# A change to a kernel

A Trainium2 kernel in Tile. Each change is traced through the code before it is run; then its result is given, and at the end why.

## The inputs

From the reference program:

~~~python
D_MODEL = 1024
BATCH = 1
SEQ = 256
DEPTH = 2
CHUNK = 64
N_A_LAYERS = DEPTH // 2
N_B_LAYERS = DEPTH - N_A_LAYERS
N_DENSE_FFN = (DEPTH + 1) // 2
N_MOE_FFN = DEPTH // 2
DEEPNORM_ALPHA = (2.0 * DEPTH) ** 0.25
DEEPNORM_BETA = (8.0 * DEPTH) ** -0.25
LN_EPS = 1e-5
RET_HEADS = 4
RET_QK_DIM = D_MODEL // RET_HEADS
RET_V_WIDTH = 2 * D_MODEL
RET_V_DIM = RET_V_WIDTH // RET_HEADS
RET_IN_WIDTH = 2 * D_MODEL + 2 * RET_V_WIDTH
ROPE_BASE = 10000.0
SB_HEADS = 16
SB_HEAD_DIM = D_MODEL // SB_HEADS
SB_QBLOCK = 128
D_FF = 2816
N_EXPERTS = 8
TOP_K = 2
D_EXPERT = 3584
kernel_name = "retention_stickbreaking_yoco_moe_deepnorm"
_drawn_inputs = setup_inputs
def setup_inputs(seed: int = 0) -> dict:
    key = jax.random.key(seed)
    ks = jax.random.split(key, 20)
    f32 = jnp.float32
    beta = DEEPNORM_BETA
    def nrm(k, shape, fan_in, gain=1.0):
        return jax.random.normal(k, shape, f32) * (fan_in ** -0.5) * gain
    x = jax.random.normal(ks[0], (BATCH, SEQ, D_MODEL), f32)
    ret_w_in = jnp.concatenate([
        nrm(ks[1], (N_A_LAYERS, D_MODEL, 2 * D_MODEL), D_MODEL),
        nrm(ks[2], (N_A_LAYERS, D_MODEL, RET_V_WIDTH), D_MODEL, beta),
        nrm(ks[3], (N_A_LAYERS, D_MODEL, RET_V_WIDTH), D_MODEL),
    ], axis=-1)
    ret_w_out = nrm(ks[4], (N_A_LAYERS, RET_V_WIDTH, D_MODEL), RET_V_WIDTH, beta)
    sb_w_kv = jnp.concatenate([
        nrm(ks[5], (D_MODEL, D_MODEL), D_MODEL),
        nrm(ks[6], (D_MODEL, D_MODEL), D_MODEL, beta),
    ], axis=-1)
    sb_w_q = nrm(ks[7], (N_B_LAYERS, D_MODEL, D_MODEL), D_MODEL)
    sb_w_out = nrm(ks[8], (N_B_LAYERS, D_MODEL, D_MODEL), D_MODEL, beta)
    ln_mix_g = 1.0 + 0.02 * jax.random.normal(ks[9], (DEPTH, D_MODEL), f32)
    ln_mix_b = 0.02 * jax.random.normal(ks[10], (DEPTH, D_MODEL), f32)
    ln_ffn_g = 1.0 + 0.02 * jax.random.normal(ks[11], (DEPTH, D_MODEL), f32)
    ln_ffn_b = 0.02 * jax.random.normal(ks[12], (DEPTH, D_MODEL), f32)
    ffn_w_in = nrm(ks[13], (N_DENSE_FFN, D_MODEL, 2 * D_FF), D_MODEL, beta)
    ffn_w_out = nrm(ks[14], (N_DENSE_FFN, D_FF, D_MODEL), D_FF, beta)
    moe_w_router = nrm(ks[15], (N_MOE_FFN, D_MODEL, N_EXPERTS), D_MODEL)
    moe_w_in = nrm(ks[16], (N_MOE_FFN, N_EXPERTS, D_MODEL, 2 * D_EXPERT), D_MODEL, beta)
    moe_w_out = nrm(ks[17], (N_MOE_FFN, N_EXPERTS, D_EXPERT, D_MODEL), D_EXPERT, beta)
    return {"x": x, "ret_w_in": ret_w_in, "ret_w_out": ret_w_out, "sb_w_kv": sb_w_kv,
            "sb_w_q": sb_w_q, "sb_w_out": sb_w_out, "ln_mix_g": ln_mix_g, "ln_mix_b": ln_mix_b,
            "ln_ffn_g": ln_ffn_g, "ln_ffn_b": ln_ffn_b, "ffn_w_in": ffn_w_in, "ffn_w_out": ffn_w_out,
            "moe_w_router": moe_w_router, "moe_w_in": moe_w_in, "moe_w_out": moe_w_out}
def setup_inputs(seed=0):
    import zlib
    import numpy as np
    out = dict(_drawn_inputs(seed))
    spreads = {}
    factors = {}
    for name, (base, spread) in spreads.items():
        noise = np.random.default_rng([zlib.crc32(name.encode()), seed]).standard_normal(out[name].shape)
        drawn = base * np.exp(spread * noise) if base else spread * noise
        out[name] = __import__('jax').numpy.asarray(drawn.astype(out[name].dtype))
    for name, factor in factors.items():
        out[name] = (out[name] * factor).astype(out[name].dtype)
    return out
~~~

## The kernel

This version passes the check below. Parts that the changes do not touch are left out, as marked.

~~~python
import math
from contextlib import ExitStack
import numpy as np
import concourse.bass as bass
import concourse.tile as tile
from concourse import mybir
from concourse.bass import ds
from concourse._compat import with_exitstack
F32 = mybir.dt.float32
FR = mybir.dt.float32r
BF = mybir.dt.bfloat16
I32 = mybir.dt.int32
AF = mybir.ActivationFunctionType
OP = mybir.AluOpType
AX = mybir.AxisListType
PSUM = bass.MemoryType.PSUM
PE = mybir.EngineType.PE
SP = mybir.EngineType.SP
ENGINES = [getattr(mybir.EngineType, e) for e in ("Activation", "DVE", "PE", "Pool", "SP")]
P = 128
S = 256
D = 1024
KD = D // P
ALPHA = 4.0 ** 0.25
EPS = 1e-5
RH = 4
DFF = 2816
NE = 8
DE = 3584
NB = 3
CAP = 32 * NB
UNITS = ((0, 2048), (2048, 1536))
SBH = 16
NEG = -1e30
CH = 2048
RAW_BASE = 6
WARM = (6, 2, 1)
RAW_MID = 6
RAW_END = 3
HL_BASE = 4
HL_EXTRA = 4
C_U = 0
C_ONE = 128
C_NU = 256
C_NO = 384
C_MASK = 512
C_W = 640
C_LT = 640
C_IOTA = 768
C_ID = 896
C_ALL = 1024
R_COS = 0
R_SIN = 256
R_DEC = 512
R_W = 512 + RH * 384
# ... lines 56 to 82 left out
def bcast_half(row, n):
    return bass.AP(tensor=row.tensor, offset=row.offset + n * 512, ap=[[0, P], [1, 512]])
class Slots:
    def __init__(self, pool, free, tag="raw"):
        self.pool, self.free, self.tag = pool, free, tag
class Stream:
    def __init__(self, raws, turn, split):
        self.raws, self.turn, self.split = raws, turn, split
        self.limit = 99
        self.loads, self.views, self.left, self.plain = [], [], [], []
        self.quarters, self.parts = [], []
        self.loaded = self.emitted = self.taken = self.finished = 0
    def add(self, load, cut, plain=False):
        self.quarters += [(len(self.loads), c) for c in cut]
        self.loads.append(load)
        self.views.append(None)
        self.left.append(len(cut))
        self.plain.append(plain)
    def pump(self):
        while self.loaded < len(self.loads):
            p = next((p for p in self.raws if p.free > 0), None)
            if p is None:
                return
            p.free -= 1
            self.views[self.loaded] = (self.loads[self.loaded](p), p)
            self.loaded += 1
    def slot(self):
        return self.turn[self.emitted % len(self.turn)]
    def used(self, c):
        self.left[c] -= 1
        if self.left[c] == 0:
            self.views[c][1].free += 1
            self.views[c] = None
            self.pump()
    def next_split(self):
        c, cut = self.quarters[self.emitted]
        v = cut(self.views[c][0])
        if self.plain[c]:
            self.parts.append((v, None))
            self.emitted += 1
            return
        q = self.slot()
        q.free -= 1
        self.parts.append((self.split(q, v), q))
        self.emitted += 1
        self.used(c)
    def ahead(self, limit=None):
        if limit is not None:
            self.limit = limit
        while (self.emitted < len(self.quarters) and self.emitted - self.finished < self.limit
               and not self.plain[self.quarters[self.emitted][0]] and self.slot().free > 0):
            self.next_split()
    def take(self, n=1):
        while self.emitted < self.taken + n:
            self.next_split()
        out = [p[0] for p in self.parts[self.taken:self.taken + n]]
        self.taken += n
        return out
    def done(self):
        q = self.parts[self.finished][1]
        if q is None:
            self.used(self.quarters[self.finished][0])
        else:
            q.free += 1
        self.parts[self.finished] = None
        self.finished += 1
        self.ahead()
@with_exitstack
def trunk_kernel(ctx, tc, x, ret_w_in, ret_w_out, sb_w_kv, sb_w_q, sb_w_out, ln_mix_g, ln_mix_b,
# ... lines 152 to 155 left out
    consts = ctx.enter_context(tc.tile_pool(name="consts", bufs=1))
    raws = ctx.enter_context(tc.tile_pool(name="raws", bufs=RAW_BASE))
    hls = ctx.enter_context(tc.tile_pool(name="hls", bufs=HL_BASE))
    res = ctx.enter_context(tc.tile_pool(name="res", bufs=1))
    small = ctx.enter_context(tc.tile_pool(name="small", bufs=2))
    psw = ctx.enter_context(tc.tile_pool(name="psw", bufs=8, space=PSUM))
    cnt = [0]
    def nm(s):
        cnt[0] += 1
        return f"{s}{cnt[0]}"
    def wtile(name="pw"):
        return psw.tile([P, 512], F32, tag="pw", name=nm(name))
    def chunk(s, shape, src, cuts, pieces=1, after=None, between=None, plain=False,
              rows="(k p) f -> p k f"):
        def load(slots):
            r = slots.pool.tile([P, CH], F32, tag=slots.tag, name=nm("raw"))[:, :shape[0] * shape[1]]
            v = r.rearrange("p (k f) -> p k f", k=shape[0])
            for i, c in enumerate(cuts if pieces == 2 else [lambda v: v]):
                if i == 1 and between is not None:
                    between()
                for at, ap in src:
                    ap = ap() if callable(ap) else ap
                    nc.sync.dma_start(c(v[at]), c(ap.rearrange(rows, p=P)))
            if after is not None:
                after()
            return v
        s.add(load, cuts, plain)
    every = slice(None)
    def by_k(s, parts, after=None, between=None, **kw):
        cuts = [lambda v, i=i: v[:, 2 * i:2 * i + 2, :] for i in range(2)]
        for i in range(2):
            src, o = [], 0
            for ap, c0, n in parts:
                src.append(((every, every, slice(o, o + n)), ap[i * 512:(i + 1) * 512, c0:c0 + n]))
                o += n
            chunk(s, (4, 512), src, cuts, after=after and (lambda i=i: after(i)),
                  between=between and (lambda i=i: between(i)), **kw)
    def by_block(s, parts, **kw):
        src, o = [], 0
        for ap, c0, n in parts:
            src.append(((every, every, slice(o, o + n)), ap[:, c0:c0 + n]))
            o += n
        chunk(s, (8, 256), src, [lambda v, i=i: v[:, :, i * P:(i + 1) * P] for i in range(2)], **kw)
    def by_row(s, ap, r0, n, **kw):
        for r in range(r0, r0 + n, 256):
            chunk(s, (2, D), [((every, every, every), ap[r:r + 256, :])],
                  [lambda v, i=i: v[:, i:i + 1, :] for i in range(2)], **kw)
    def by_k_plain(s, ap, c0, n):
        for k in range(KD):
            chunk(s, (1, n), [((every, every, every), lambda k=k: ap()[k * P:(k + 1) * P, c0:c0 + n])],
                  [lambda v: v[:, 0, :]], plain=True)
    def by_row_plain(s, ap, r0, n):
        for r in range(r0, r0 + n, 256):
            chunk(s, (2, D), [((every, every, every), lambda r=r: ap()[r:r + 256, :])],
                  [lambda v, i=i: v[:, i, :] for i in range(2)], plain=True, rows="(p k) f -> p k f")
    def split(slots, v):
        a = v.shape[1]
        w = slots.pool.tile([P, CH], FR, tag=slots.tag, name=nm("w"))
        hv = w[:, :1024].rearrange("p (a b) -> p a b", a=a)
        lv = w[:, 1024:].rearrange("p (a b) -> p a b", a=a)
        nc.scalar.copy(hv, v)
        nc.vector.tensor_sub(lv, v, hv.bitcast(F32))
        return hv, lv
    base = Slots(hls, HL_BASE, "w")
    st = Stream([Slots(raws, RAW_BASE)], [base], split)
# ... lines 221 to 224 left out
    def add_v(h, **kw):
        by_k(st, [(w_in, 2 * D + h * 512, 512)], **kw)
    def add_g(h, **kw):
        by_k(st, [(w_in, 4 * D + h * 512, 512)], **kw)
    def add_qk(h, after=None):
        by_block(st, [(w_in, h * 256, 256)])
        by_block(st, [(w_in, D + h * 256, 256)], after=after)
    def add_w(h):
        by_row(st, w_o, h * 512, 512)
    def load_rot():
        nc.sync.dma_start(rot, const_r[:, :R_DEC])
    def load_dec(h):
        nc.sync.dma_start(dec[h], const_r[:, R_DEC + h * 384:R_DEC + (h + 1) * 384])
    def load_consts():
        for h in range(1, RH):
            load_dec(h)
        nc.sync.dma_start(iota1, const_a[:, C_IOTA:C_IOTA + 128])
        nc.sync.dma_start(ca, const_a[:, :C_W])
        nc.sync.dma_start(wr, moe_w_router[0].rearrange("(k p) e -> p k e", p=P))
        nc.sync.dma_start(rc[:, 1, :], const_a[:, C_LT:C_LT + 64])
        for i, row in enumerate((ln_mix_g[1], ln_mix_b[1])):
            nc.sync.dma_start(gbr[i * KD:(i + 1) * KD, :], row.rearrange("(k p) -> k p", p=P))
    def load_x(n, ts=(0, 1)):
        for t in ts:
            nc.sync.dma_start(xs[t][:, half(n)], x[0, t * P:(t + 1) * P, half(n)])
    by_k(st, [(w_in, 2 * D, 512)], pieces=2, after=lambda i: load_x(1) if i == 0 else None,
         between=lambda i: load_x(0, (1,)) if i == 0 else None)
    add_qk(0, after=load_rot)
    for h in range(RH):
        add_g(h, after=(lambda i: i and load_dec(0), lambda i: i and load_consts(), None, None)[h])
# ... lines 255 to 261 left out
    FFN = [(5 * 512, 256)] + [(j * 512, 512) for j in range(5)]
# ... lines 263 to 272 left out
    def add_kq(c):
        for o in range(c * 256, c * 256 + 256, P):
            by_block(st, [(wkv, o, P), (wq, o, P)])
    def add_sv(c):
        by_k(st, [(wkv, D + c * 512, 512)])
# ... lines 278 to 288 left out
            def of(w, e=e, dyn=dyn):
                return w[ds(which[e], 1)].rearrange("o a f -> (o a) f") if dyn else w[e]
# ... lines 291 to 299 left out
    def split_psum(p, h, lo):
        nc.scalar.copy(h, p)
        nc.vector.tensor_sub(lo, p, h.bitcast(F32))
    def mm3(o, sh, sl, mh, ml, first, last):
        nc.tensor.matmul(o, sl, mh, start=first, stop=False)
        nc.tensor.matmul(o, sh, mh, start=False, stop=False)
        nc.tensor.matmul(o, sh, ml, start=False, stop=last)
    def tok_part(hl, i, t, dst):
        h, lo = hl
        for kk in range(2):
            k = 2 * i + kk
            mm3(dst, xT_h[:, k, t * P:(t + 1) * P], xT_l[:, k, t * P:(t + 1) * P],
                h[:, kk, :], lo[:, kk, :], k == 0, k == KD - 1)
    def gemm_tok(dst, post):
        for i in range(4):
            hl = st.take()[0]
            for t in range(2):
                tok_part(hl, i, t, dst[t])
                if i == 3:
                    post(t)
            st.done()
    def gemm_feat(o, post=None):
        h, lo = st.take()[0]
        for k in range(KD):
            nc.tensor.matmul(o, lo[:, k, :], xT_h[:, k, :], start=(k == 0), stop=False)
            nc.tensor.matmul(o, h[:, k, :], xT_h[:, k, :], start=False, stop=False)
            nc.tensor.matmul(o, h[:, k, :], xT_l[:, k, :], start=False, stop=(k == KD - 1))
        if post is not None:
            post()
        st.done()
    def out_mm(hl, k, a, acc, t, n, first, last):
        h, lo = hl
        mm3(acc[n], a[0][:, k, t * P:(t + 1) * P], a[1][:, k, t * P:(t + 1) * P],
            h[:, 0, n * 512:(n + 1) * 512], lo[:, 0, n * 512:(n + 1) * 512], first, last)
    def gemm_out(nk, a, accs, first, mid=None):
        for k in range(nk):
            hl = st.take()[0]
            for t in range(2):
                for n in range(2):
                    out_mm(hl, k, a, accs[t], t, n, first and k == 0, False)
            if mid is not None and k in mid:
                mid[k]()
            st.done()
    def new_acc(name):
        return [[wtile(name) for _ in range(2)] for _ in range(2)]
    def keep_warm(n, s, m):
        p = wtile("warm")
        for _ in range(n):
            nc.tensor.matmul(p, s, m, start=True, stop=True)
    def trans4(src, k0, nk):
        p = wtile("pt")
        pv = p.rearrange("p (k n) -> p k n", k=4)
        for k in range(nk):
            nc.tensor.transpose(pv[:, k, :], src[:, (k0 + k) * P:(k0 + k + 1) * P], ident)
        return pv[:, :nk, :]
    def transpose_x(t, js=(0, 1)):
        pv = [trans4(xs[t], j * 4, 4) for j in js]
        for j, p in zip(js, pv):
            split_psum(p, xT_h[:, j * 4:j * 4 + 4, t * P:(t + 1) * P], xT_l[:, j * 4:j * 4 + 4, t * P:(t + 1) * P])
    def split_T(src, dh, dl, t):
        nk = src.shape[1] // P
        split_psum(trans4(src, 0, nk), dh[:, :nk, t * P:(t + 1) * P], dl[:, :nk, t * P:(t + 1) * P])
    def load_gb(g_row, b_row, pool):
        gb = []
        for i, row in enumerate((g_row, b_row)):
            gb.append([pool.tile([P, 512], F32, tag=f"t{2 * i + n}", name=nm("ln")) for n in range(2)])
            for n in range(2):
                nc.gpsimd.dma_start(gb[i][n], bcast_half(row, n))
        return gb
    def rstd_of(stats, mv=None, rs=None):
        if mv is None:
            mv = small.tile([P, 2], F32, tag="mv", name=nm("mv"))
            rs = small.tile([P, 1], F32, tag="rs", name=nm("rs"))
        nc.vector.bn_aggr(mv, stats)
        nc.gpsimd.tensor_scalar(rs, mv[:, 1:2], EPS, None, OP.add)
        nc.gpsimd.tensor_tensor(rs, rs, neghalf, OP.pow)
        return mv, rs
    def half(n):
        return slice(n * 512, (n + 1) * 512)
    class Norm:
        def __init__(self, t, gb, x=None):
            self.x, self.gb = xs[t] if x is None else x, gb
            self.st = small.tile([P, 2, 6], F32, tag="st", name=nm("st")) if gb else None
            self.mv = self.rs = self.nmr = None
        def sum(self, n, f):
            xv = self.x[:, half(n)]
            nc.vector.scalar_tensor_tensor(xv, xv, ALPHA, f, OP.mult, OP.add)
            self.stats(n)
        def stats(self, n, cols=None):
            nc.vector.bn_stats(self.st[:, n, :], self.x[:, cols or half(n)])
        def rstd(self, act=False):
            self.mv, self.rs = rstd_of(self.st, self.mv, self.rs)
            if act:
                if self.nmr is None:
                    self.nmr = small.tile([P, 1], F32, tag="nmr", name=nm("nmr"))
                nc.gpsimd.tensor_scalar(self.nmr, self.mv[:, 0:1], self.rs, -1.0, OP.mult, OP.mult)
        def centre(self, n):
            xv = self.x[:, half(n)]
            nc.vector.scalar_tensor_tensor(xv, xv, self.mv[:, 0:1], self.gb[0][n], OP.subtract, OP.mult)
        def scale(self, n):
            xv = self.x[:, half(n)]
            nc.vector.scalar_tensor_tensor(xv, xv, self.rs, self.gb[1][n], OP.mult, OP.add)
        def normalise(self, *ns):
            for n in ns:
                xv = self.x[:, half(n)]
                nc.scalar.activation(xv, xv, AF.Identity, bias=self.nmr, scale=self.rs)
        def affine(self, n, mul, add):
            xv = self.x[:, half(n)]
            mul.tensor_mul(xv, xv, self.gb[0][n])
            add.tensor_add(xv, xv, self.gb[1][n])
    def finish(groups, accs, gb, dst, last=False):
        norm = [Norm(t, gb) for t in range(2)]
        hls_ = [st.take(4) for _ in groups]
        if last:
            st.turn = [base]
        def part(i, t, n, k):
            out_mm(hls_[i][k], k, groups[i], accs[t], t, n, False, i == 1 and k == 3)
        for i, n in ((0, 0), (0, 1), (1, 0), (1, 1)):
            for k in range(4):
                part(i, 0, n, k)
            if i == 1:
                norm[0].sum(n, accs[0][n])
        norm[0].rstd()
        for f in (norm[0].centre, norm[0].scale):
            for n in range(2):
                f(n)
# ... lines 426 to 451 left out
    ident = consts.tile([P, P], F32, name="ident")
    iota1 = consts.tile([P, P], F32, name="iota1")
    nc.sync.dma_start(ident, const_a[:, C_ID:C_ID + 128])
    p1 = consts.tile([P, 2, NE], F32, name="p1")
    nmax = consts.tile([P, 1], I32, name="nmax")
    over = consts.tile([P, NE], I32, name="over")
    neghalf = consts.tile([P, 1], F32, name="neghalf")
    nc.gpsimd.memset(neghalf, -0.5)
    ones = consts.tile([P, 32], F32, name="ones")
    nc.gpsimd.memset(ones, 1.0)
    rc = consts.tile([P, 4, 64], F32, tag="g", name="rc")
# ... lines 463 to 465 left out
    p2, gates = [rc[:, 3, 16 * i:16 * i + 16].rearrange("p (t e) -> p t e", t=2) for i in range(2)]
    p1o, gates_o = [rc[:, 2, 16 * i:16 * i + 16].rearrange("p (t e) -> p t e", t=2) for i in range(2)]
    over_o, which_t = [rc[:, 2, 32 + 8 * i:40 + 8 * i].bitcast(I32) for i in range(2)]
    gbw = consts.tile([P, 2, NE], F32, name="gbw")
    xs = [res.tile([P, D], F32, name=f"x{t}") for t in range(2)]
    xtp = ctx.enter_context(tc.tile_pool(name="xtp", bufs=1))
    xT_h = xtp.tile([P, KD, S], FR, name="xT_h", tag="xT_h")
    xT_l = xtp.tile([P, KD, S], FR, name="xT_l", tag="xT_l")
    att = ExitStack()
    ap = att.enter_context(tc.tile_pool(name="attc", bufs=1, side="right"))
    neg_u = ap.tile([P, P], FR, name="neg_u")
    neg_o = ap.tile([P, P], FR, name="neg_o")
    idb = ap.tile([P, P], BF, name="idb")
    mkb = ap.tile([P, P], BF, name="mkb")
    dense = ExitStack()
    hls2 = dense.enter_context(tc.tile_pool(name="hls2", bufs=HL_EXTRA, side="right"))
    extra = Slots(hls2, HL_EXTRA, "w")
    i = (n_ffn - 8) % 8
    st.turn = [base if (q - i) % 8 < 4 else extra for q in range(8)]
    with tc.tile_pool(name="ret", bufs=1, side="right") as rp, tc.tile_pool(name="ret2", bufs=2, side="right") as rp2:
        rot = rp.tile([P, R_DEC], F32, name="rot")
        dec = [rp.tile([P, 384], F32, name=f"dec{h}") for h in range(RH)]
        ca = rp.tile([P, C_W], F32, name="ca")
        gbr = rp.tile([2 * KD, P], F32, name="gbr")
        wm = rp.tile([P, 512], BF, name="wm")
# ... lines 491 to 497 left out
        def do_qk(h, mid=None):
            r = []
            for i in range(2):
                dst = wtile("pq").rearrange("p (b n) -> p b n", b=2)
                def rope():
                    a = rp.tile([P, 2, S], F32, tag="ra", name=nm("ra"))
                    b = rp.tile([P, 2, S], F32, tag="rb", name=nm("rb"))
                    nc.vector.tensor_mul(a, dst, cos)
                    nc.vector.tensor_mul(b, dst, sin)
                    o = rp.tile([P, 2, S], F32, tag=f"rot{i}", name=nm("rot"))
                    nc.gpsimd.tensor_sub(o[:, 0, :], a[:, 0, :], b[:, 1, :])
                    nc.gpsimd.tensor_add(o[:, 1, :], a[:, 1, :], b[:, 0, :])
                    r.append(o)
# ... lines 511 to 515 left out
        def do_s(h):
            r = qk[h]
            s = rp.tile([P, 512], F32, tag="ra", name=nm("st"))[:, :384]
# ... lines 519 to 525 left out
            sh = rp.tile([P, 384], FR, tag="sh", name=nm("sh"))
            sl = rp.tile([P, 384], FR, tag="sl", name=nm("sl"))
            split_psum(s, sh, sl)
            qk[h] = sh, sl
        def new_v(h):
            vv[h] = [rp2.tile([P, 2, 512], FR, tag=tag, name=nm(tag)) for tag in ("vh", "vl")]
        def keep_v(h, t, p):
            split_psum(p, vv[h][0][:, t, :], vv[h][1][:, t, :])
        def do_v(h):
            dst = [wtile("pv") for _ in range(2)]
            new_v(h)
            gemm_tok(dst, lambda t: keep_v(h, t, dst[t]))
# ... lines 538 to 560 left out
        def do_g(h):
            dst = [wtile("pg") for _ in range(2)]
            gg[h] = gs = rp.tile([P, 2, 512], F32, tag="g", name=nm("g"))
            gemm_tok(dst, lambda t: nc.scalar.activation(gs[:, t, :], dst[t], AF.Silu))
        def do_o(h):
# ... lines 566 to 568 left out
                po = wtile("po")
# ... lines 570 to 573 left out
            for t in range(2):
                bs = small.tile([P, 1, 6], F32, tag="bs", name=nm("bs"))
# ... lines 576 to 581 left out
        def do_t(h):
            oh = rp2.tile([P, 4, S], FR, tag="oh", name=nm("oh"))
            ol = rp2.tile([P, 4, S], FR, tag="ol", name=nm("ol"))
            for t in range(2):
                split_T(gg[h][:, t, :], oh, ol, t)
            oo[h] = (oh, ol)
        sums = rp.tile([P, 2, NE], F32, name="sums")
        def later_consts():
            for o, c in ((ub, C_U), (ob, C_ONE), (neg_u, C_NU), (neg_o, C_NO), (mkb, C_MASK)):
                nc.gpsimd.tensor_copy(o, ca[:, c:c + 128])
            nc.gpsimd.tensor_copy(idb, ident)
            p = wtile("pr")
            nc.tensor.transpose(p[:, :2 * KD], gbr, ident[:2 * KD, :2 * KD])
            bw = rp.tile([P, KD, NE], F32, name="bw")
            for i, o in ((1, bw), (0, wr)):
                gv = p[:, i * KD:(i + 1) * KD].rearrange("p (k o) -> p k o", o=1).to_broadcast((P, KD, NE))
                nc.vector.tensor_tensor(o, wr, gv, OP.mult)
            for i, o in enumerate((wr, bw)):
                nc.vector.tensor_reduce(sums[:, i, :], o.rearrange("p k e -> p e k"), axis=AX.X, op=OP.add)
        def later_sums():
            p = wtile("pr")
            for i, c in enumerate((C_NO, C_ONE)):
                nc.tensor.matmul(p[:, i * NE:(i + 1) * NE], ca[:, c:c + 128], sums[:, i, :], start=True, stop=True)
            nc.vector.tensor_copy(gbw, p[:, :2 * NE].rearrange("p (i e) -> p i e", i=2))
# ... lines 606 to 625 left out
    with tc.tile_pool(name="ffn", bufs=2, side="right") as fp, tc.tile_pool(name="ffn1", bufs=1, side="right") as fp1:
        gb = load_gb(ln_ffn_g[0], ln_ffn_b[0], fp1)
        accs = new_acc("facc")
        def pair(post):
            p = wtile("pf")
            gemm_feat(p[:, 0:S])
            gemm_feat(p[:, S:2 * S], lambda: post(p))
        def new_h():
            return [fp.tile([P, 4, S], FR, tag=tag, name=nm(tag)) for tag in ("hh", "hl")]
        ht = new_h()
        hs = fp.tile([P, 2, 512], F32, tag="hs", name=nm("hs"))
# ... lines 637 to 639 left out
        for j in range(1, 6):
            old, hs = hs, fp.tile([P, 2, 512], F32, tag="hs", name=nm("hs"))
            if j > 1:
                prev, ht = ht, new_h()
            def gate(i, p):
                nc.scalar.activation(hs[:, i, :], p, AF.Silu)
            def up(i, p):
                hv, lv = [x[:, 2 * i:2 * i + 2, :].rearrange("p a n -> p (a n)") for x in ht]
                nc.vector.tensor_mul(hs[:, i, :], hs[:, i, :], p)
                nc.scalar.copy(hv, hs[:, i, :])
                nc.vector.tensor_sub(lv, hs[:, i, :], hv.bitcast(F32))
# ... lines 651 to 664 left out
    def new_hot(e):
        return mp2.tile([P, 2, P], F32, tag=f"g{e % 2}", name=nm("g"))
    def one_hot(e, pos):
        g = new_hot(e)
        for t in range(2):
            nc.vector.tensor_scalar(g[:, t, :], iota1, pos[:, t, e:e + 1], None, OP.is_equal)
        return g
    def blocks(w, j=32):
        v = w.rearrange("p (b t j) -> p b t j", t=4, j=j)
        return [v[:, :, t, :] for t in range(4)]
    def new_gather():
        a, b = wtile("pgx"), wtile("pgx")
        return [a[:, :256], a[:, 256:], b[:, :256]]
    def gather_mm(ps, g, t):
        for r in range(NB):
            for c, x_ in enumerate(blocks(xs[t])):
                nc.tensor.matmul(ps[r][c * 32:(c + 1) * 32].rearrange("p (b j) -> p b j", j=32),
                                 g[:, t, r * 32:(r + 1) * 32], x_, start=(t == 0 and r != 1), stop=(t == 1),
                                 skip_group_check=True)
    def gather_T(ps):
        xg = mp.tile([P, NB, KD, 32], F32, tag=("xgh", "xgl")[cnt_xg[0] % 2], name=nm("xg"))
        cnt_xg[0] += 1
        for r in range(NB):
            nc.vector.transpose(xg[:, r].rearrange("p k s -> p (k s)"), ps[r])
        return xg
    cnt_xg = [0]
    def gather(g):
        ps = new_gather()
        for t in range(2):
            gather_mm(ps, g, t)
        return gather_T(ps)
    raw_mid = ctx.enter_context(tc.tile_pool(name="raw_mid", bufs=RAW_MID))
    st.raws.append(Slots(raw_mid, RAW_MID))
    st.pump()
    mp = ctx.enter_context(tc.tile_pool(name="moe", bufs=1))
    with att:
        sp = att.enter_context(tc.tile_pool(name="sb", bufs=1, side="right"))
        sp2 = att.enter_context(tc.tile_pool(name="sb2", bufs=2, side="right"))
        gb = load_gb(ln_mix_g[1], ln_mix_b[1], mp)
        vs = {}
        def keep_v(c, t, p):
            if t == 0:
                vs[c] = sp.tile([P, 2, 512], F32, name=nm("sbv"), tag="sbv")
            nc.scalar.copy(vs[c][:, t, :], p)
        oT, kq, zt = {}, {}, {}
        def kq_half(pair, i):
            if i == 0:
                kq[pair] = mp.tile([P, 2, S], F32, tag=f"hs{pair % 2}", name=nm("kq"))
            dst = wtile("pf")[:, :S]
            gemm_feat(dst, lambda: nc.scalar.activation(kq[pair][:, i, :], dst, AF.Copy, scale=(1.0, 0.125)[i]))
        def att_a(pair):
            o = kq[pair]
            k, q = o[:, 0, :], o[:, 1, :]
            a = sp.tile([P, 2, 384], F32, tag="sn", name=nm("sn"))
            nh = sp2.tile([P, 2, 384], FR, tag="snh", name=nm("snh"))
            nl = sp2.tile([P, 2, 384], FR, tag="snl", name=nm("snl"))
# ... lines 721 to 738 left out
        def att_c(pair):
            zs, nh, nl = zt[pair]
            zt[pair] = a = sp.tile([P, 2, 384], F32, tag="sa", name=nm("sa"))
            for i in range(2):
                z = zs[i]
                for part in (nh, nl):
                    last = part is nl
                    nc.tensor.matmul(z, neg_u, part[:, i, :], start=False, stop=False, skip_group_check=True)
                    nc.tensor.matmul(z[:, 128:256], neg_o, part[:, i, 256:384], start=False, stop=last,
                                     skip_group_check=True)
                nc.scalar.activation(a[:, i, :], z, AF.Exp)
        def att_e(pair):
            c, b = divmod(pair, 4)
            a = zt[pair]
            if b == 0:
                oT[c] = [(mp if c else sp).tile([P, 4, S], FR, tag=tag, name=nm(tag)) for tag in ("xgh", "xgl")]
            po = wtile("pso")
            for j, cols_ in enumerate((slice(0, 256), slice(128, 256))):
                for i in range(2):
                    hd = b * 2 + i
                    nc.tensor.matmul(po[i * 64:(i + 1) * 64, cols_], vs[c][:, j, hd * 64:(hd + 1) * 64],
                                     a[:, i, j * 256:j * 256 + 256 - j * 128], start=(j == 0), stop=(j == 1))
            split_psum(po[:, 0:256], oT[c][0][:, b, :], oT[c][1][:, b, :])
# ... lines 762 to 778 left out
        def part0(t, acc, ks, free):
            for k in ks:
                for n in range(2):
                    out_mm(hl0[k], k, oT[0], acc, t, n, k == 0, False)
                if free:
                    st.done()
# ... lines 785 to 794 left out
        mp2 = ctx.enter_context(tc.tile_pool(name="moe2", bufs=1, side="right", reuse_waits="tile"))
        raw_end = ctx.enter_context(tc.tile_pool(name="raw_end", bufs=RAW_END, side="right", reuse_waits="tile"))
        st.raws.append(Slots(raw_end, RAW_END))
        st.pump()
        xa = xtp.tile([P, 2, D], F32, tag="xT_h", name="xa")
        rt = mp.tile([P, P], F32, tag="gT0", name="rt")
        lg, rank, mask, ex = [rt[:, 64 + 16 * i:80 + 16 * i].rearrange("p (t e) -> p t e", t=2) for i in range(4)]
        mb = consts.tile([P, 2, NE], BF, name="mb")
        mx = consts.tile([P, 2], F32, name="mx")
        nm_f = consts.tile([P, 1], F32, name="nm_f")
        cc = rt[:, 0:64].bitcast(BF).rearrange("p (a i b) -> p a i b", a=NE, i=2)
        c1, c2 = cc[:, :, 0, :], cc[:, :, 1, :]
        norm = [Norm(t, gb) for t in range(2)]
        hl1 = st.take(4)
        st.ahead(0)
        xf = {}
        def part1(t, n, ks, free=False):
            for k in ks:
                out_mm(hl1[k], k, oT[1], accs[t], t, n, False, k == 3)
                if free:
                    st.done()
        def turn(t, j):
            pv = trans4(xs[t], j * 4, 4)
            xf[t, j] = mp.tile([P, 4, P], F32, tag=f"hs{j}", name=nm("xf"))
            nc.scalar.copy(xf[t, j], pv)
        pls = {}
        def logits(t, j):
            if j == 0:
                pls[t] = wtile("pl")[:, :NE]
            for k in range(4):
                nc.tensor.matmul(pls[t], xf[t, j][:, k, :], wr[:, j * 4 + k, :],
                                 start=(j == 0 and k == 0), stop=(j == 1 and k == 3))
        def ranks(t):
            lgt = lg[:, t, :]
            nc.vector.scalar_tensor_tensor(lgt, gbw[:, 0, :], norm[t].mv[:, 0:1], pls[t], OP.mult, OP.add)
            nc.vector.scalar_tensor_tensor(lgt, lgt, norm[t].rs, gbw[:, 1, :], OP.mult, OP.add)
            le = lgt.rearrange("p (e o) -> p e o", o=1).to_broadcast((P, NE, NE))
            lo = lgt.rearrange("p (o e) -> p o e", o=1).to_broadcast((P, NE, NE))
            nc.vector.tensor_tensor(c2, lo, le, OP.is_equal)
            nc.vector.tensor_tensor(c1, lo, le, OP.is_gt)
            nc.vector.tensor_mul(c2, c2, lt)
            nc.vector.tensor_reduce(rank[:, t, :], cc.rearrange("p a i b -> p a (i b)"), axis=AX.X, op=OP.add)
            nc.vector.tensor_scalar(mb[:, t, :], rank[:, t, :], 1.5, None, OP.is_lt)
        def warm(n):
            keep_warm(n, oT[1][0][:, 0, 0:128], oT[1][0][:, 0:2, :])
        g0 = new_hot(0)
        def place(t):
            pp = wtile("pp")[:, 0:8]
            if t == 1:
                nc.tensor.matmul(pp, ob, mb[:, 0, :], start=True, stop=False)
            nc.tensor.matmul(pp, ub, mb[:, t, :], start=(t == 0), stop=True)
            nc.vector.tensor_mul(p1[:, t, :], pp, mb[:, t, :])
            nc.vector.tensor_scalar(g0[:, t, :], iota1, p1[:, t, 0:1], None, OP.is_equal)
        def offset_mm(ps):
            for r in range(NB):
                for c in range(4):
                    for n in range(2):
                        nc.tensor.matmul(ps[r][c * 32:(c + 1) * 32, n * P:(n + 1) * P]
                                         .rearrange("p (b j) -> p b j", j=32), ones[0:1, :],
                                         blocks(gb[1][n][0:1, :])[c], start=False, stop=False,
                                         skip_group_check=True)
# ... lines 856 to 895 left out
        def turns():
# ... lines 897 to 915 left out
            for t in range(2):
                nc.vector.tensor_tensor(tmp, sel, of(p1[:, t, :]), OP.mult)
                nc.vector.tensor_reduce(p1o[:, t, :], tmp, axis=AX.X, op=OP.add)
                nc.vector.tensor_tensor(tmp, sel, of(gates[:, t, :]), OP.mult)
                nc.vector.tensor_reduce(gates_o[:, t, :], tmp, axis=AX.X, op=OP.add)
        def flag(o, i):
            return nc.values_load(o[0:1, i:i + 1], engines=[PE], min_val=0, max_val=1,
                                  skip_runtime_bounds_check_because="written by a comparison")
        def router_rest():
            nc.vector.tensor_scalar(mask, rank, 1.5, None, OP.is_lt)
            nc.vector.tensor_mul(ex, ex, mask)
            nc.vector.tensor_reduce(mx, ex, axis=AX.X, op=OP.add)
            nc.vector.reciprocal(mx, mx)
            nc.vector.tensor_tensor(gates, ex, mx.rearrange("p (t o) -> p t o", o=1).to_broadcast((P, 2, NE)),
                                    OP.mult)
            nc.vector.tensor_reduce(nm_f, pc[:, :8], axis=AX.X, op=OP.max)
            nc.vector.tensor_copy(nmax, nm_f)
            turns()
            nc.vector.tensor_scalar(p2, p1, float(CAP), None, OP.subtract)
            for t in range(2):
                for n in range(2):
                    nc.vector.tensor_add(xs[t][:, half(n)], xs[t][:, half(n)], gb[1][n])
                nc.scalar.activation(xa[:, t, :], xs[t], AF.Copy, scale=ALPHA)
        st.raws.append(base)
        st.pump()
        nc.scalar.activation(ex, ex, AF.Exp)
        gather_mm(first, g0, 1)
        third0 = flag(over, 0)
        xg = gather_T(first)
        nc.scalar.preload_act_table_set("silu_and_others")
    def slots(g, e, gates):
        p = wtile("pgt")
        for t in range(2):
            nc.tensor.transpose(p[:, t * P:(t + 1) * P], g[:, t, :], ident)
        for t in range(2):
            nc.tensor.matmul(p[:, 256:257], g[:, t, :], gates[:, t, e:e + 1], start=(t == 0), stop=(t == 1),
                             skip_group_check=True)
        gT = [pool.tile([P, P], FR, tag="gT0", name=nm("gT")) for pool in (mp, mp2)]
        for t in range(2):
            nc.scalar.copy(gT[t], p[:, t * P:(t + 1) * P])
        gs = mp.tile([P, 1], F32, tag="gs", name=nm("gs"))
        nc.scalar.copy(gs, p[:, 256:257])
        return gT, gs
    def mm_tiles(nb, o, lhs, cols, first, last, shared=False):
        for r in nb:
            for c, w in enumerate(cols):
                ov = o[r][c * 32:(c + 1) * 32]
                if len(w.shape) == 3:
                    ov = ov.rearrange("p (b j) -> p b j", j=w.shape[2])
                nc.tensor.matmul(ov, lhs[r], w, start=first and not (shared and r == 1), stop=last,
                                 skip_group_check=True)
    def by_need(s, nk, group, third, mm):
        if third is None:
            for k in range(nk):
                mm(range(NB), k, s.take()[0])
                s.done()
            return
        for k0 in range(0, nk, group):
            ks = range(k0, min(k0 + group, nk))
            w = s.take(len(ks))
            for k in ks:
                mm(range(NB - (k > 0)), k, w[k - k0])
            if k0 == 0:
                s.done()
            with tc.If(third > 0):
                for k in ks:
                    if k > 0:
                        mm(range(NB - 1, NB), k, w[k - k0])
            for k in ks:
                if k > 0:
                    s.done()
    def gemm_e(s, xg, n, third, group=4):
        o = [wtile("pe")[:, :n // 4] for _ in range(NB)]
        by_need(s, KD, group, third, lambda nb, k, w: mm_tiles(nb, o, [xg[:, r, k, :] for r in range(NB)], blocks(w, 64),
                                                        k == 0, k == KD - 1))
        return o
    def down(s, hT, nk, po, first, last, third):
        by_need(s, nk, 8, third, lambda nb, k, w: mm_tiles(nb, po, [hT[:, r, k, :] for r in range(NB)],
                                                        [w[:, c * 256:(c + 1) * 256] for c in range(4)],
                                                        first and k == 0, last and k == nk - 1, True))
    def alternate(o):
        return o.rearrange("p (b j k) -> p b k j", k=2, j=32)
    def pairs(h):
        return h.rearrange("p (b k j) -> p b k j", k=2, j=32)
    def new_po():
        a, b = wtile("po"), wtile("po")
        return [a[:, :256], a[:, 256:], b[:, :256]]
    def rows_of(po, gs):
        y = [mp.tile([P, 512], F32, tag=f"hs{n}", name=nm("y")) for n in range(2)]
        for r in range(NB):
            for c in range(4):
                (nc.scalar.copy if r < 2 or c % 2 == 0 else nc.vector.tensor_copy)(
                    y[c // 2][r * 32:(r + 1) * 32, c % 2 * 256:(c % 2 + 1) * 256], po[r][c * 32:(c + 1) * 32])
        out_ = []
        for n in range(2):
            yh, yl = [mp.tile([P, 512], FR, tag=f"t{2 * n + i}", name=nm("y"))[:CAP] for i in range(2)]
            nc.scalar.activation(yh, y[n][:CAP], AF.Copy, scale=gs[:CAP])
            nc.vector.scalar_tensor_tensor(yl, y[n][:CAP], gs[:CAP], yh.bitcast(F32), OP.mult, OP.subtract)
            out_.append((yh, yl))
        return out_
    def scatter(rows, gT, norm=None):
        for n in range(2):
            for t in range(2):
                p = wtile("psc")
                for i in range(2):
                    nc.tensor.matmul(p, gT[t][:CAP], rows[n][i], start=(i == 0), stop=(i == 1))
                nc.vector.tensor_add(xa[:, t, half(n)], xa[:, t, half(n)], p)
                if norm is not None:
                    norm[t].stats(n)
    def experts(s, pos, gates, g, xg, norm, hook=None, most=None, third0=None):
        pend = done = po = None
        third = [third0] + [None] * (NE - 1)
        for e in range(NE):
            for u, (c0, n) in enumerate(UNITS):
                hs = mp2.tile([P, NB, 512], F32, tag="hs", name=nm("hs"))[:, :, :n // 4]
                pg = gemm_e(s, xg, n, third[e], 2 if (e, u) == (0, 0) else 4)
                for r in range(NB):
                    nc.scalar.activation(pairs(hs[:, r, :]), alternate(pg[r]), AF.Silu)
                if hook is not None:
                    hook()
                    hook = None
                if most is not None and (e, u) == (4, 0):
                    most.append(nc.values_load(nmax[0:1, 0:1], min_val=0, max_val=S))
                if u == 1:
                    if done is not None:
                        scatter(*done)
                    sl = slots(g, e, gates)
                    if e + 1 < NE:
                        if third0 is not None:
                            third[e + 1] = flag(over_o, e + 1)
                        g = one_hot(e + 1, pos)
                        nxt = gather(g)
                pu = gemm_e(s, xg, n, third[e], 2 if (e, u) == (0, 0) else 4)
                if most is not None and (e, u) == (0, 0):
                    which[1:] = [nc.values_load(which_t[0:1, i:i + 1], engines=[SP], min_val=0, max_val=NE - 1,
                                                skip_runtime_bounds_check_because="a rank among NE")
                                 for i in range(1, NE)]
                hT = xtp.tile([P, NB, 16, 32], F32, tag="xT_l", name=nm("hT"))[:, :, :n // P]
                for r in range(NB):
                    nc.vector.tensor_mul(pairs(hs[:, r, :]), pairs(hs[:, r, :]), alternate(pu[r]))
                for r in range(NB):
                    nc.vector.transpose(hT[:, r].rearrange("p k s -> p (k s)"), hs[:, r, :])
                if pend is not None:
                    if pend[1] == 0:
                        po = new_po()
                    down(s, *pend[0], po, pend[1] == 0, pend[1] == 1, third[e - (u == 0)])
                    if pend[1] == 1:
                        done = (rows_of(po, sl[1]), sl[0])
                pend = ((hT, n // P), u)
            if e + 1 < NE:
                xg = nxt
        if most is not None:
            tc.mark_branch_hint_location("more", 0, engines=[e for e in ENGINES if e != PE])
        down(s, *pend[0], po, False, True, third[NE - 1])
        scatter(rows_of(po, sl[1]), sl[0], norm)
        for t in range(2):
            norm[t].rstd(t == 1)
    norm = [Norm(t, [], xa[:, t, :]) for t in range(2)]
    for t in range(2):
        norm[t].st = small.tile([P, 2, 6], F32, tag="st", name=nm("st"))
    most = []
    experts(st, p1o, gates_o, g0, xg, norm, router_rest, most, third0)
    gbt = raw_end.tile([P, 2, 2, 512], F32, tag="raw", name="gbt")
    for i, row in enumerate((ln_ffn_g[1], ln_ffn_b[1])):
        for n in range(2):
            nc.sync.dma_start(gbt[:, i, n, :], bcast_half(row, n))
    for t in range(2):
        norm[t].gb = [[gbt[:, i, n, :] for n in range(2)] for i in range(2)]
    def more(pos):
        st2 = Stream([Slots(raws, RAW_BASE)], [base], split)
        add_experts(st2)
        st2.pump()
        g = one_hot(0, pos)
        experts(st2, pos, gates, g, gather(g), norm)
    with tc.If(most[0] > CAP, label="more"):
        more(p2)
        with tc.If(most[0] > 2 * CAP):
            nc.vector.tensor_scalar(p2, p2, float(CAP), None, OP.subtract)
            more(p2)
    def store(t, n):
        nc.sync.dma_start(out[0, t * P:(t + 1) * P, half(n)], xa[:, t, half(n)])
    norm[1].normalise(0, 1)
    for n in range(2):
        norm[0].centre(n)
    for n in range(2):
        norm[0].scale(n)
        store(0, n)
    for n in range(2):
        norm[1].affine(n, nc.vector, nc.vector)
        store(1, n)
_INS = ["x", "ret_w_in", "ret_w_out", "sb_w_kv", "sb_w_q", "sb_w_out", "ln_mix_g", "ln_mix_b", "ln_ffn_g",
        "ln_ffn_b", "ffn_w_in", "ffn_w_out", "moe_w_router", "moe_w_in", "moe_w_out"]
_OUTS = [((1, 256, 1024), "float32")]
def kernel(**inputs):
    import concourse.bacc as _bacc
    from concourse.bass_utils import run_bass_kernel_spmd as _run
    nc = _bacc.Bacc("TRN2", target_bir_lowering=False, num_devices=1)
    given = {n: np.ascontiguousarray(inputs[n]) for n in _INS}
    given["const_a"], given["const_r"] = _constants()
    arrays, args = {}, []
    for name, a in given.items():
        arrays[f"in_{name}_dram"] = a
        args.append(nc.dram_tensor(f"in_{name}_dram", a.shape, mybir.dt.from_np(a.dtype), kind="ExternalInput").ap())
    for i, (shape, dtype) in enumerate(_OUTS):
        args.append(nc.dram_tensor(f"out_{i}_dram", shape, mybir.dt.from_np(np.dtype(dtype)),
# ... lines 1121 to 1126 left out
~~~

## The check

Each version is built for the chip and then run in the instruction-level simulator with its race detector on. The run must end, and the outputs must be finite and agree with the reference within bounds. A version can fail by a data race, a semaphore race, a deadlock, NaN or inf, wrong values, a read of memory that it has not written, or a refusal by the build. The simulator fills memory that was never written with NaN and refuses most reads of bytes that still belong to an earlier tile. Tile gives a tile its slot at its first write; tiles of one tag take their slots in the order in which the code first writes them, while other ready work may be reordered; a deadlock over slots is found when the kernel is built. The race detector takes semaphore waits and drains, with what follows from them, as order. Queue order serves between TensorE's matmuls and transposes, except in the row-tile case below; on another engine it does not order a compute instruction's write after an earlier compute instruction's read, whatever the distance. It also counts as data races, when nothing orders them, two engines on one PSUM bank and 32-partition quadrant, reads included; two matmuls from different row tiles of one tiling mode into one bank and quadrant; and two Pool instructions in which different Q7 cores both read or both write the same 16 partitions, the cores being counted from each operand's start partition. A wait on an engine's compute instruction covers its earlier compute instructions. Most reads of SBUF or PSUM bytes last written under another tensor's name are refused, padding included.

## Change 1, to the kernel above

~~~diff
--- before.py
+++ after.py
@@ -34,7 +34,7 @@
 NEG = -1e30
 CH = 2048
 RAW_BASE = 6
-WARM = (6, 2, 1)
+WARM = (6, 2, 1, 4)
 RAW_MID = 6
 RAW_END = 3
 HL_BASE = 4
@@ -345,7 +345,7 @@
     def keep_warm(n, s, m):
         p = wtile("warm")
         for _ in range(n):
-            nc.tensor.matmul(p, s, m, start=True, stop=True)
+            nc.tensor.matmul(p[:, :m.shape[-1]] if len(m.shape) == 2 else p, s, m, start=True, stop=True)
     def trans4(src, k0, nk):
         p = wtile("pt")
         pv = p.rearrange("p (k n) -> p k n", k=4)
@@ -392,6 +392,17 @@
             if act:
                 if self.nmr is None:
                     self.nmr = small.tile([P, 1], F32, tag="nmr", name=nm("nmr"))
+                nc.gpsimd.tensor_scalar(self.nmr, self.mv[:, 0:1], self.rs, -1.0, OP.mult, OP.mult)
+        def fast_rstd(self, act):
+            if self.mv is None:
+                self.mv = small.tile([P, 2], F32, tag="mv", name=nm("mv"))
+                self.rs = small.tile([P, 1], F32, tag="rs", name=nm("rs"))
+                if act:
+                    self.nmr = small.tile([P, 1], F32, tag="nmr", name=nm("nmr"))
+            nc.vector.bn_aggr(self.mv, self.st)
+            nc.vector.tensor_scalar(self.rs, self.mv[:, 1:2], EPS, None, OP.add)
+            nc.gpsimd.tensor_tensor(self.rs, self.rs, neghalf, OP.pow)
+            if act:
                 nc.gpsimd.tensor_scalar(self.nmr, self.mv[:, 0:1], self.rs, -1.0, OP.mult, OP.mult)
         def centre(self, n):
             xv = self.x[:, half(n)]
@@ -943,18 +954,21 @@
         third0 = flag(over, 0)
         xg = gather_T(first)
         nc.scalar.preload_act_table_set("silu_and_others")
-    def slots(g, e, gates):
+    def slots(g, e, gates, last=False):
         p = wtile("pgt")
         for t in range(2):
             nc.tensor.transpose(p[:, t * P:(t + 1) * P], g[:, t, :], ident)
         for t in range(2):
             nc.tensor.matmul(p[:, 256:257], g[:, t, :], gates[:, t, e:e + 1], start=(t == 0), stop=(t == 1),
                              skip_group_check=True)
-        gT = [pool.tile([P, P], FR, tag="gT0", name=nm("gT")) for pool in (mp, mp2)]
-        for t in range(2):
-            nc.scalar.copy(gT[t], p[:, t * P:(t + 1) * P])
+        gT = [pool.tile([P, P], F32 if last else FR, tag="gT0", name=nm("gT")) for pool in (mp, mp2)]
         gs = mp.tile([P, 1], F32, tag="gs", name=nm("gs"))
         nc.scalar.copy(gs, p[:, 256:257])
+        for t in range(2):
+            if last:
+                nc.scalar.activation(gT[t], p[:, t * P:(t + 1) * P], AF.Copy, scale=gs)
+            else:
+                nc.scalar.copy(gT[t], p[:, t * P:(t + 1) * P])
         return gT, gs
     def mm_tiles(nb, o, lhs, cols, first, last, shared=False):
         for r in nb:
@@ -1000,14 +1014,17 @@
     def new_po():
         a, b = wtile("po"), wtile("po")
         return [a[:, :256], a[:, 256:], b[:, :256]]
-    def rows_of(po, gs):
+    def rows_of(po, gs, last=False):
         y = [mp.tile([P, 512], F32, tag=f"hs{n}", name=nm("y")) for n in range(2)]
-        for r in range(NB):
-            for c in range(4):
-                (nc.scalar.copy if r < 2 or c % 2 == 0 else nc.vector.tensor_copy)(
-                    y[c // 2][r * 32:(r + 1) * 32, c % 2 * 256:(c % 2 + 1) * 256], po[r][c * 32:(c + 1) * 32])
         out_ = []
         for n in range(2):
+            for c in (2 * n, 2 * n + 1):
+                for r in range(NB):
+                    (nc.scalar.copy if r == 0 or r == 2 and c % 2 == 0 else nc.vector.tensor_copy)(
+                        y[n][r * 32:(r + 1) * 32, c % 2 * 256:(c % 2 + 1) * 256], po[r][c * 32:(c + 1) * 32])
+            if last:
+                out_.append((y[n][:CAP],))
+                continue
             yh, yl = [mp.tile([P, 512], FR, tag=f"t{2 * n + i}", name=nm("y"))[:CAP] for i in range(2)]
             nc.scalar.activation(yh, y[n][:CAP], AF.Copy, scale=gs[:CAP])
             nc.vector.scalar_tensor_tensor(yl, y[n][:CAP], gs[:CAP], yh.bitcast(F32), OP.mult, OP.subtract)
@@ -1039,7 +1056,7 @@
                 if u == 1:
                     if done is not None:
                         scatter(*done)
-                    sl = slots(g, e, gates)
+                    sl = slots(g, e, gates, most is not None and e == NE - 1)
                     if e + 1 < NE:
                         if third0 is not None:
                             third[e + 1] = flag(over_o, e + 1)
@@ -1065,16 +1082,31 @@
             if e + 1 < NE:
                 xg = nxt
         if most is not None:
+            sums = [[wtile("psc") for _ in range(2)] for _ in range(2)]
+            for t in range(2):
+                for n in range(2):
+                    nc.tensor.matmul(sums[t][n], ident, xa[:, t, half(n)], start=True, stop=False)
             tc.mark_branch_hint_location("more", 0, engines=[e for e in ENGINES if e != PE])
         down(s, *pend[0], po, False, True, third[NE - 1])
-        scatter(rows_of(po, sl[1]), sl[0], norm)
+        if most is None:
+            scatter(rows_of(po, sl[1]), sl[0], norm)
+            for t in range(2):
+                norm[t].fast_rstd(t == 1)
+            return None
+        keep_warm(WARM[3], ident, ident)
+        rows = rows_of(po, sl[1], True)
         for t in range(2):
-            norm[t].rstd(t == 1)
+            for n in range(2):
+                nc.tensor.matmul(sums[t][n], sl[0][t][:CAP], rows[n][0], start=False, stop=True)
+                nc.vector.bn_stats(norm[t].st[:, n, :], sums[t][n])
+                nc.scalar.copy(xa[:, t, half(n)], sums[t][n])
+            norm[t].fast_rstd(t == 1)
+        return sums
     norm = [Norm(t, [], xa[:, t, :]) for t in range(2)]
     for t in range(2):
         norm[t].st = small.tile([P, 2, 6], F32, tag="st", name=nm("st"))
     most = []
-    experts(st, p1o, gates_o, g0, xg, norm, router_rest, most, third0)
+    sums = experts(st, p1o, gates_o, g0, xg, norm, router_rest, most, third0)
     gbt = raw_end.tile([P, 2, 2, 512], F32, tag="raw", name="gbt")
     for i, row in enumerate((ln_ffn_g[1], ln_ffn_b[1])):
         for n in range(2):
@@ -1087,21 +1119,34 @@
         st2.pump()
         g = one_hot(0, pos)
         experts(st2, pos, gates, g, gather(g), norm)
+    ot = raw_end.tile([P, 2, D], F32, tag="raw", name="ot")
+    def part(t, n, x):
+        if t == 0:
+            nc.vector.scalar_tensor_tensor(ot[:, t, half(n)], x, norm[t].mv[:, 0:1], norm[t].gb[0][n],
+                                           OP.subtract, OP.mult)
+        else:
+            nc.scalar.activation(ot[:, t, half(n)], x, AF.Identity, bias=norm[t].nmr, scale=norm[t].rs)
+    for t in range(2):
+        for n in range(2):
+            part(t, n, sums[t][n])
     with tc.If(most[0] > CAP, label="more"):
         more(p2)
         with tc.If(most[0] > 2 * CAP):
             nc.vector.tensor_scalar(p2, p2, float(CAP), None, OP.subtract)
             more(p2)
+        for t in range(2):
+            for n in range(2):
+                part(t, n, xa[:, t, half(n)])
     def store(t, n):
-        nc.sync.dma_start(out[0, t * P:(t + 1) * P, half(n)], xa[:, t, half(n)])
-    norm[1].normalise(0, 1)
+        nc.sync.dma_start(out[0, t * P:(t + 1) * P, half(n)], ot[:, t, half(n)])
     for n in range(2):
-        norm[0].centre(n)
-    for n in range(2):
-        norm[0].scale(n)
+        ov = ot[:, 0, half(n)]
+        nc.vector.scalar_tensor_tensor(ov, ov, norm[0].rs, norm[0].gb[1][n], OP.mult, OP.add)
         store(0, n)
     for n in range(2):
-        norm[1].affine(n, nc.vector, nc.vector)
+        ov = ot[:, 1, half(n)]
+        nc.vector.tensor_mul(ov, ov, norm[1].gb[0][n])
+        nc.vector.tensor_add(ov, ov, norm[1].gb[1][n])
         store(1, n)
 _INS = ["x", "ret_w_in", "ret_w_out", "sb_w_kv", "sb_w_q", "sb_w_out", "ln_mix_g", "ln_mix_b", "ln_ffn_g",
         "ln_ffn_b", "ffn_w_in", "ffn_w_out", "moe_w_router", "moe_w_in", "moe_w_out"]
~~~

### Trace

1. Hunks in diff order.
- `WARM` gains a fourth entry, 4.
- `keep_warm` narrows the output to `p[:, :m.shape[-1]]` for a 2-D `m`; tag "pw".
- `Norm.fast_rstd` is new: `bn_aggr` and the EPS add on VectorE, pow and `nmr` on GpSimd; tags "mv", "rs", "nmr".
- `slots` gains `last`: `gT` (tag "gT0") is F32 and scaled by `gs`; the `gs` copy moves ahead.
- `rows_of` reorders the copies from `po`, changes their engines, and returns bare `y[n][:CAP]` when `last`.
- The `slots` call passes `last` for e = 7 of the first `experts` call.
- End of `experts`: four "pw" tiles `sums` seeded from `xa`, one warm tile, final matmuls, `bn_stats` and a copy out of `sums`, which is returned.
- Tail: new tile `ot` (tag "raw", `raw_end`, 3 slots), `part` run before and inside `tc.If`, stores from `ot`.

2. `keep_warm`. The printed caller passes `oT[1][0][:, 0:2, :]`, 3-D, so it keeps `p`. The new call has `m = ident`, [128,128] F32: output `p[:, :128]`, K = 128, M = 128, N = 128. The shapes match. The tile is never read, and its slot frees after four matmuls.

3. `fast_rstd`. Is `nmr` ever None when used? First call, t = 0: `mv` is None, so `mv` and `rs` are allocated and `act` is False. For t = 1, `nmr` is allocated too. Calls from `more` reuse those tiles. `small` has 2 slots a tag and two norms hold one each. `rs` goes VectorE write, GpSimd read and write in place; all three GpSimd operands start at partition 0 in SBUF, so each core stays on its own 16 partitions. Tile puts a wait on each read after write of `rs`.

4. `slots`, last. `p[:, t*128:(t+1)*128]` is the transpose of `g[:, t, :]`: partition = slot, column = token. `p[:, 256:257]` holds the gate per slot on all 128 partitions, so `gs` is fully written. `scale=gs` multiplies row `slot` by its gate, which replaces the scaling dropped from `rows_of`. The `start=True` matmul at column 256 clears bits of the bank, not data, as the Trainium skill page "PSUM — Partial Sum Buffer" states, so the transposes survive. F32 and FR are both 4 bytes: 512 bytes a partition, no growth in "gT0".

5. `rows_of` engines. `and` binds tighter than `or`: ScalarE for r = 0, and for r = 2 with even c. n = 0: c = 0 gives r0 ScalarE, r1 VectorE, r2 ScalarE; c = 1 gives ScalarE, VectorE, VectorE. `po[0]` and `po[1]` are halves of bank `a`, so at c = 0 ScalarE reads `a[0:32, :256]` and VectorE reads `a[0:32, 256:]`: one bank, one quadrant, two engines. Is that ordered? Both are views of one tile, and Tile serialises same-bank accesses of two engines within a tensor, so a wait lies between them. Coverage: `y[n]` gets partitions 0 to 95, columns 0 to 511, by n = 1, c = 3, r = 2 at the latest; readers take `[:CAP]` = 96 partitions. Nothing unwritten is read.

6. PSUM slots up to the end of the first `experts`. At e = 7, u = 1, `new_po()` runs (`pend[1] == 0`) and holds 2 banks. `pu` is read by `tensor_mul` and freed. `sums` takes 4, the final `down` takes none, the warm tile takes 1: 2 + 4 + 1 = 7 of 8. `po` frees after `rows_of`.

7. Values in `sums`. `scatter(*done)` for expert 6 ran at e = 7, u = 1, so `xa` is complete but for expert 7 when `ident` copies it with `start=True`. Between that and the `start=False` matmul, `down` uses `first=False` on the `po` banks and the warm matmuls start in their own bank. The bits of `sums` stay set and the second matmul adds. Operands: `sl[0][t][:CAP]` [96,128] F32, `rows[n][0]` [96,512] F32, output 128 × 512, one bank. The group spans the `tc.If(third > 0)` in `down`, which touches only `po[2]`.

8. Two readers of `sums[t][n]`: `bn_stats` on VectorE and `nc.scalar.copy` on ScalarE, same bank, all quadrants. The check counts read against read. The same per-tensor bank tracking as in step 5 orders them. Later `part(0, n, sums[0][n])` on VectorE follows the ScalarE copy on that tile, and `part(1, n, ...)` on ScalarE follows `bn_stats` through `nmr`, which depends on `bn_aggr`. The scalar operands of `part` are in SBUF and only one tensor input is in PSUM.

9. Slots of "pw" inside `more`. The last read of `sums` is the `part` loop printed before `with tc.If(most[0] > CAP`; inside the block `part` reads `xa`. A Tile `If` is scheduled as a unit, so all four banks are free on entry and `more` has 8, with peak use 2 (`po`) + 3 (`pu`) + 2 (gather) at most 7.

10. Slots of "raw" in `raw_end`, 3 slots. `gbt` is 2·2·512·4 = 8192 bytes; `ot` is 2·1024·4 = 8192 bytes; a chunk is 2048·4 = 8192 bytes. No growth. The stream's chunks there are last read by the `down` of expert 7's first unit. `gbt` is written first, `ot` second, in code order; `part(0, 0, ...)` writes `ot` and reads `gbt`, so both need a slot: 2 of 3. Neither waits on work that depends on itself, since `down` needs neither. `st2` uses only `raws`. The pool carries `reuse_waits="tile"`. `ot` is first written after `fast_rstd`, which follows the final `down` on TensorE and with it the earlier `down` that last reads those chunks, so the reuse is ordered by data flow.

11. Arithmetic of the tail. t = 0: `ot = (x − mean)·g`, then `ot·rs + b`, the old `centre` and `scale`. t = 1: `x·rs + nmr` with `nmr = −mean·rs`, then `·g`, `+ b`. All four halves of `ot` are written before the branch, so the skipped path reads written bytes. On the taken path `xa` holds the copy from `sums`, `scatter` adds with `norm[t].stats(n)`, `fast_rstd` refreshes `mv`, `rs`, `nmr`, and `part` overwrites `ot`. With 256·2/8 = 64 tokens an expert on average and CAP = 96, the branch is probably skipped. The removed `normalise`, `centre`, `scale`, `affine` took their waits with them; the stores now wait on `ot`.

12. Tags "hs0"/"hs1" in `mp`, one slot: `y` of expert 6 is read by the split before the last `y` is written, and the last `y` is read by the final matmuls before `more`. `add_experts` and `turns` are left out; the diff does not alter how much of the stream is taken.

13. Weighing. No step ends in a certain fault: banks peak at 7, SBUF does not grow, and values match on both paths. The riskiest new access is `nc.vector.bn_stats(norm[t].st[:, n, :], sums[t][n])` beside `nc.scalar.copy(xa[:, t, half(n)], sums[t][n])`; it is closed by `sums = [[wtile("psc") ...` making each a single one-bank tile under Tile's bank tracking. Next come the same pairing in `rows_of` and the group held open across `tc.If`. The version is expected to pass.

Verdict before the run: it passes the check (chance of passing: 66 in 100).

### Result

The version passed the check.

## Why change 1 passed

A near version deadlocked:

~~~text
DeadlockException: Deadlock detected!
Tile pe1313_13229 (needed by I-13238, InstMatmult from kernel.py::979) is waiting for a slot of tag 'pw' of pool 'psw' (bufs=8); all of that tag's slots are held by pe1311_13227, pe1312_13228, po1300_13016, po1301_13017, psc1222_12233, psc1223_12234, psc1224_12235, psc1225_12236.
Tile raw1314_13242 (needed by I-13243, InstDMACopy from kernel.py::178) is waiting for a slot of tag 'raw' of pool 'raws' (bufs=6); all of that tag's slots are held by raw1304_13094, raw1305_13120, raw1306_13146, raw1307_13172, raw1308_13198, raw1309_13224.
If the tiles on a line above must be live at the same time, raise bufs= for their tag or give some of them another tag.
[cut]
~~~

From that version to this one:

~~~diff
--- before.py
+++ after.py
@@ -1100,4 +1100,5 @@
                 nc.tensor.matmul(sums[t][n], sl[0][t][:CAP], rows[n][0], start=False, stop=True)
                 nc.vector.bn_stats(norm[t].st[:, n, :], sums[t][n])
+                nc.scalar.copy(xa[:, t, half(n)], sums[t][n])
             norm[t].fast_rstd(t == 1)
         return sums
@@ -1130,7 +1131,4 @@
             part(t, n, sums[t][n])
     with tc.If(most[0] > CAP, label="more"):
-        for t in range(2):
-            for n in range(2):
-                nc.vector.tensor_copy(xa[:, t, half(n)], sums[t][n])
         more(p2)
         with tc.If(most[0] > 2 * CAP):
~~~

The place most open to breaking was the slot count of tag "pw": 8 slots, four of them now taken by the one-bank tiles `sums`. Tile frees a tile after its last access and schedules a `tc.If` block as a unit. In this version `nc.scalar.copy(xa[:, t, half(n)], sums[t][n])` saves the sums in `experts`, and the last read of `sums` is `part(t, n, sums[t][n])`, before `with tc.If(most[0] > CAP, label="more")`. Inside the block `part` reads `xa`, so `more` starts with all 8 slots.

The near version made that copy with `nc.vector.tensor_copy(xa[:, t, half(n)], sums[t][n])` as the first lines of the block. Its message lists the holders: psc1222 to psc1225, po1300 and po1301, pe1311 and pe1312, 4 + 2 + 2 = 8, while pe1313, the third tile of `gemm_e`, waits. That is 9 tiles for 8 slots. The message does not say why the four "psc" tiles are still held after their last read; likely a tile made outside the block and read inside it is kept for the whole block. The "raw" line follows: those chunks wait for the blocked matmuls.

The deciding rule, slots held against `bufs=8`, comes from the message, and so does the fact that the four "psc" tiles are still held inside the block of the near version; where the last read of `sums` stands in each version comes from the code.

On a chip. No chip run of this version is shown, and a pass in the simulator leaves that open.

The trace in hindsight. Step 9 decided it: the last read of `sums` stands before the branch, so `more` has 8 slots; the near version's message confirms this was the risk. Step 9's peak of 7 is a loose count: `gather` is read out before `new_po()` is called, and `rows_of` has read the older `po` by then, so the tiles that must be live together in `more` are 2 (`po`) + 3 (one `gemm_e`) = 5, as in the message. The result settles, for the check only, the doubts on two engines reading one bank (steps 5 and 8), the group held open across `tc.If` (step 7) and the reuse of "raw" in `raw_end` (step 10). Step 12 rested on left-out lines. Step 11's skipped branch was a guess; no message shows the branch taken, so its values there count as not run.

To carry over. When a change keeps PSUM tiles alive up to a `tc.If` block, find their last read; if it lies inside the block, count those tiles as held throughout it and add them to the block's own peak against `bufs`.
